# A change to a kernel

A Trainium2 kernel in Tile. Each change is traced through the code before it is run; then its result is given, and at the end why.

## The inputs

From the reference program:

~~~python
D_MODEL = 1024
BATCH = 1
SEQ = 2048
DEPTH = 1
DEC_BATCH = 8
DEC_SEQ = 1
PAST_LEN = 2048
PAGE_SIZE = 128
D_A = 512
HD_A = 64
H_A = D_A // HD_A
KV_A = 2
G_A = H_A // KV_A
WINDOW = 128
N_BUCKETS = 32
MAX_DIST = 128
D_B = 512
H_B = 8
DH_B = D_B // H_B
CHUNK_B = 128
D_C = 512
H_C = 4
DK_TOT = D_C // 2
DK_C = DK_TOT // H_C
DV_C = D_C // H_C
GLA_RANK = 16
GLA_TAU = 16.0
GLA_CHUNK = 64
D_MIX = D_A + D_B + D_C
EPS = 1e-6
NEG = -1e30
SPLITS = [D_A, KV_A * HD_A, KV_A * HD_A, D_A,
          D_B, D_B, D_B,
          DK_TOT, DK_TOT, D_C, D_C, GLA_RANK]
D_IN = sum(SPLITS)
kernel_name = "hymba_swa_gmlp_gla_step"
_first_inputs = setup_inputs
_narrow_inputs = setup_inputs
~~~

The reference program's inputs, by name, type and shape:

~~~text
x_prompt: float32 [1, 2048, 1024]
x_sample: float32 [8, 1, 1024]
state_swa_k: float32 [1, 8, 128, 2, 64]
state_swa_v: float32 [1, 8, 128, 2, 64]
state_gla: float32 [1, 8, 4, 64, 128]
rel_bias: float32 [32, 8]
norm_g: float32 [1, 1024]
w_in: float32 [1, 1024, 4368]
sinks: float32 [1, 8]
spatial_w: float32 [1, 8, 128, 128]
spatial_b: float32 [1, 8, 128]
chunk_ln_g: float32 [1, 512]
chunk_ln_b: float32 [1, 512]
gla_w_up: float32 [1, 16, 256]
gla_b_up: float32 [1, 256]
gla_norm_g: float32 [1, 512]
w_out: float32 [1, 1536, 1024]
final_norm_g: float32 [1024]
~~~

## The kernel

This version passes the check below. Parts that the changes do not touch are left out, as marked.

~~~python
import math
from contextlib import ExitStack
import concourse.bass as bass
import concourse.tile as tile
from concourse import mybir
from concourse._compat import with_exitstack
from concourse.masks import make_identity
F32 = mybir.dt.float32
F16 = mybir.dt.float16
BF16 = mybir.dt.bfloat16
I32 = mybir.dt.int32
U32 = mybir.dt.uint32
AF = mybir.ActivationFunctionType
ALU = mybir.AluOpType
AX = mybir.AxisListType
PSUM = bass.MemoryType.PSUM
DRAM = bass.MemoryType.DRAM
SEQ = 2048
NB = 8
DM = 1024
DMIX = 1536
EPS = 1e-6
NCH = 8
CT = SEQ // NCH
NTILE = SEQ // 128
# ... lines 26 to 36 left out
def hybrid_step_kernel(ctx: ExitStack, tc: tile.TileContext, I, O):
    nc = tc.nc
    V, S, G, PE, SP = nc.vector, nc.scalar, nc.gpsimd, nc.tensor, nc.sync
    cst = ctx.enter_context(tc.tile_pool(name="cst", bufs=1))
    sm = ctx.enter_context(tc.tile_pool(name="sm", bufs=4))
    hp_ = ctx.enter_context(tc.tile_pool(name="hT", bufs=8))
    sl_ = ctx.enter_context(tc.tile_pool(name="slot", bufs=4))
    one = ctx.enter_context(tc.tile_pool(name="one", bufs=1))
    wk = ctx.enter_context(tc.tile_pool(name="wk", bufs=2))
    psp = ctx.enter_context(tc.tile_pool(name="psp", bufs=3, space=PSUM))
    psm = ctx.enter_context(tc.tile_pool(name="psm", bufs=5, space=PSUM))
    dr = ctx.enter_context(tc.tile_pool(name="dr", bufs=1, space=DRAM))
    cnt = [0]
    ONE = ("sinkc", "selc", "sw0", "sla", "slx", "sqd", "ski", "spr")
    WB = {"ph": 1, "yy": 6}
    def nm(s):
        cnt[0] += 1
        return f"{s}_{cnt[0]}"
    def small(shape, dt=F32, tag=None):
        w = 1
        for d in shape[1:]:
            w *= d
        return sm.tile(shape, dt, tag=tag or f"sm{w}", name=nm("sm"), bufs=1 if tag in ONE else 8 if w <= 16 else 4)
    def pbank():
        return psp.tile([128, 512], F32, tag="pp", name=nm("pp"))
    def mbank():
        return psm.tile([128, 512], F32, tag="mx", name=nm("mx"))
    def hbuf(shape, dt):
        return hp_.tile(shape, dt, tag="hT", name=nm("hb"))
    def slot(shape, dt):
        return sl_.tile(shape, dt, tag="slot", name=nm("sl"))
    def w4(tag, shape, dt=F32):
        return wk.tile(shape, dt, tag=tag, name=nm(tag), bufs=WB.get(tag, 2))
    y_d = dr.tile([SEQ + NB, DMIX], F32, name="y_d")
    e_d = dr.tile([8, ETAB], F32, name="e_d")
    hs_d = dr.tile([16, DM], F16, name="hs_d")
    ys_d = dr.tile([16, DMIX], F16, name="ys_d")
    sp_d = dr.tile([NB, DIN], F32, name="sp_d")
    w_in = I["w_in"][0]
    w_out = I["w_out"][0]
    xp = I["x_prompt"][0]
    xs = I["x_sample"].rearrange("b t d -> (b t) d")
    ident = cst.tile([128, 128], F32, name="ident")
    ones = cst.tile([128, 128], F32, name="ones")
    upm = cst.tile([128, 128], F32, name="upm")
    gcol = cst.tile([128, 8], F32, name="gcol")
    gmax2 = cst.tile([128, 1], F32, name="gmax2")
    sinkb = cst.tile([128, 8], F32, name="sinkb")
    hs = cst.tile([128, 8, 16], F16, name="hs")
    LR = cst.tile([128, NTILE, 16], F32, name="LR")
    invs = cst.tile([128, 16], F32, name="invs")
# ... lines 88 to 124 stand in the diff
    INVI = {}
    def prep_slice(name, idx, cols, stage, dst, junk):
        n = sum(w for _, w in cols)
        inv = invs[:, idx:idx + 1]
        INVI[name] = inv
        st = {}
        def load():
            sg = stage()
            st["sg"] = sg
            c = 0
            for off, w in cols:
                for i, (ap, k0, k1) in enumerate(sg):
                    SP.dma_start(out=ap[:, :, c:c + w],
                                 in_=w_in[k0 * 128:k1 * 128, off:off + w].rearrange("(k p) n -> p k n", p=128))
                c += w
        def sq():
            st["dst"] = dst()
            SL[name] = st["dst"]
            acc = small([128, len(st["sg"])])
            for i, (ap, k0, k1) in enumerate(st["sg"]):
                jk = st["dst"][:, 0, k0:k1, :].bitcast(BF16)
                S.activation(out=jk, in_=ap, func=AF.Square, accum_out=acc[:, i:i + 1])
# ... lines 147 to 156 stand in the diff
        def split(a, b):
            def f():
                for ap, k0, k1 in st["sg"]:
                    for k in range(max(a, k0), min(b, k1)):
                        src = ap[:, k - k0, :]
                        hi = st["dst"][:, 0, k, :]
                        lo = st["dst"][:, 1, k, :]
                        gk = st["gs"][:, k:k + 1]
                        S.activation(out=hi, in_=src, func=AF.Copy, scale=gk)
                        V.scalar_tensor_tensor(out=lo, in0=src, scalar=gk, in1=hi, op0=ALU.mult, op1=ALU.subtract)
            return f
        return [load, sq, split(0, 4), split(4, 8)]
    def stage_h(n):
        def f():
            return [(hbuf([128, 4, n], F32), 0, 4), (hbuf([128, 4, n], F32), 4, 8)]
        return f
    def stage_slot(n):
        def f():
            return [(slot([128, 8, n], F32), 0, 8)]
        return f
    def dst_slot(n):
        return lambda: slot([128, 2, 8, n], F16)
    def dst_one(n):
        return lambda: one.tile([128, 2, 8, n], F16, tag="s1", name=nm("s1"))
    hT = {}
    xst = {}
    def h_alloc(c):
        hT[c] = hbuf([128, 2, 8, CT], F16)
    def x_bufs(j):
        if "buf" not in xst:
            xst["buf"] = slot([128, 4096], F32)
        b = xst["buf"][:, j * 2048:(j + 1) * 2048]
        return b[:, 0:DM], b[:, DM:2 * DM].bitcast(F16).rearrange("p (a b) -> p a b", a=2)
    def x_load(t):
# ... lines 191 to 202 stand in the diff
    def h_tile(t):
        c, j = divmod(t, 2)
        if j == 0:
            h_alloc(c)
        xt, xh = x_bufs(j)
        norm_split(xt, xh, 128)
        for hl in range(2):
            SP.dma_start_transpose(out=hT[c][:, hl, :, j * 128:(j + 1) * 128], in_=xh[:, hl, :])
    def hs_prep():
        xt, xh = x_bufs(0)
        xt, xh = xt[:NB], xh[:NB]
        SP.dma_start(out=xt, in_=xs)
        norm_split(xt, xh, NB)
        for hl in range(2):
            SP.dma_start(out=hs_d[hl * 8:(hl + 1) * 8, :], in_=xh[:, hl, :])
        SP.dma_start_transpose(out=hs, in_=hs_d)
    PASSES = ((0, 0), (0, 1), (1, 0))
    def mm_col(name, c0, m, c):
        ps = pbank()
        w, h = SL[name], hT[c]
        n = 0
        for k in range(8):
            for wl, hl in PASSES:
                PE.matmul(ps[:m, :CT], w[:, wl, k, c0:c0 + m], h[:, hl, k, :], start=(n == 0), stop=(n == 23))
                n += 1
        return ps
    def mm_tok(name, c0, n_, c, j):
        ps = pbank()
# ... lines 231 to 241 left out
    def sample_proj(name, n, outs, keep=None):
        w = SL[name]
        nt = (n + 127) // 128
        ps = mbank()
        for ct in range(nt):
# ... lines 247 to 253 left out
        col = keep if keep is not None else sm.tile([128, 4, 8], F32, tag="scol", name=nm("scol"), bufs=2)
        tmp = sm.tile([128, 4, 8], F32, tag="stmp", name=nm("stmp"), bufs=2)
        pv = ps.rearrange("p (a b) -> p a b", b=16)
        inv = INVI[name]
        S.activation(out=tmp[:, :nf, :], in_=pv[:, :nf, 8:16], func=AF.Copy, scale=inv)
        V.scalar_tensor_tensor(out=col[:, :nf, :], in0=pv[:, :nf, 0:8], scalar=inv, in1=tmp[:, :nf, :],
                               op0=ALU.mult, op1=ALU.add)
        if n % 128:
            m = n % 128
            S.activation(out=tmp[:m, nf, :], in_=pv[:m, nf, 8:16], func=AF.Copy, scale=inv[:m])
            V.scalar_tensor_tensor(out=slr, in0=pv[:m, nf, 0:8], scalar=inv[:m], in1=tmp[:m, nf, :],
                                   op0=ALU.mult, op1=ALU.add)
# ... lines 266 to 273 left out
    def startup_consts():
# ... lines 275 to 278 left out
        V.tensor_reduce(out=gm, in_=gcol, axis=AX.X, op=ALU.max, apply_absolute_value=True)
        ps = mbank()
        PE.matmul(ps[:1, 0:128], gm, ident, start=True, stop=True)
        m1 = small([1, 1])
        V.tensor_reduce(out=m1, in_=ps[:1, 0:128], axis=AX.X, op=ALU.max)
# ... lines 284 to 286 left out
        V.tensor_copy(out=g1, in_=ps2[:, 0:1])
        V.tensor_tensor(out=gmax2, in0=g1, in1=g1, op=ALU.mult)
    def late_consts():
# ... lines 290 to 293 left out
        relx = sm.tile([33, 8], F32, tag="relx", name="relx", bufs=1)
# ... lines 295 to 298 left out
        ps = mbank()
        PE.matmul(ps[:8, :ETAB], relx, oh, start=True, stop=True)
        et = w4("yy", [8, ETAB])
        V.tensor_copy(out=et, in_=ps[:8, :ETAB])
# ... lines 303 to 323 left out
        V.tensor_scalar(out=cS, in0=INVI["A0"], scalar1=INVI["A1"], scalar2=0.125 / (QS * QS), op0=ALU.mult, op1=ALU.mult)
        V.tensor_scalar(out=hgA, in0=INVI["A2"], scalar1=0.5, scalar2=None, op0=ALU.mult)
        V.tensor_scalar(out=cA, in0=hgA, scalar1=INVI["A1"], scalar2=1.0 / QS, op0=ALU.mult, op1=ALU.mult)
# ... lines 327 to 352 left out
    def unit_va(c, j):
        def f():
            t = 2 * c + j
            ps = mm_tok("A1", 128, 144, c, j)
            vt = sm.tile([128, 2, 2, 64], F16, tag="vt", name=nm("vt"), bufs=5)
# ... lines 358 to 363 left out
            if t == NTILE - 1:
# ... lines 365 to 382 left out
    def unit_gate(name, hg, c, j):
        def f():
# ... lines 385 to 388 left out
            V.scalar_tensor_tensor(out=g, in0=g, scalar=1.0, in1=ps, op0=ALU.add, op1=ALU.mult)
        return f
    ast = {}
    def a_scores(n, hb):
        def f():
            c, j = divmod(n, 2)
            W = 256 if n else 128
# ... lines 396 to 398 left out
            for pr in range(2):
# ... lines 400 to 407 left out
                V.scalar_tensor_tensor(out=L[:, 2 * pr:2 * pr + 2, :], in0=pv, scalar=cS,
                                       in1=BM["t"][:, h0:h0 + 2, 256 - W:256], op0=ALU.mult, op1=ALU.add)
        return f
    def a_soft(n, hb):
        def f():
# ... lines 413 to 415 left out
            V.tensor_reduce(out=mx, in_=L, axis=AX.X, op=ALU.max)
# ... lines 417 to 419 left out
            V.tensor_scalar(out=nb, in0=m2, scalar1=-1.0, scalar2=PBIAS, op0=ALU.mult, op1=ALU.add)
            sd = small([128, 4])
            V.tensor_tensor(out=sd, in0=sk, in1=nb, op=ALU.add)
            den = small([128, 4])
            for i in range(4):
                S.activation(out=L[:, i, :], in_=L[:, i, :], func=AF.Exp, bias=nb[:, i:i + 1],
                             accum_out=den[:, i:i + 1])
# ... lines 427 to 431 left out
    def a_split(n, hb):
        def f():
            st = ast[n, hb]
            L = st["L"]
            W = 256 if n else 128
# ... lines 437 to 440 left out
            V.tensor_tensor(out=den2, in0=st["den"], in1=st["es"], op=ALU.add)
            if hb == 0:
                rc = sm.tile([128, 8], F32, tag="rc", name=nm("rc"), bufs=3)
# ... lines 444 to 448 left out
            nt = 4 * (W // 128)
            PT = w4("pt", [128, 2, nt, 128], F16)
# ... lines 451 to 484 left out
    def consts_B():
# ... lines 486 to 489 left out
        wsT["bs"] = sm.tile([128, 8], F32, tag="bs", name="bs", bufs=1)
# ... lines 491 to 495 left out
        SP.dma_start(out=bsr, in_=I["spatial_b"][0])
        for q in range(2):
            ps = mbank()
            for i in range(4):
                PE.transpose(ps[:, i * 128:(i + 1) * 128], ws[:, 4 * q + i, :], ident)
            V.tensor_tensor(out=wsT["w"][:, 4 * q:4 * q + 4, :], in0=ps.rearrange("p (a b) -> p a b", a=4),
                            in1=upm.unsqueeze(1).to_broadcast([128, 4, 128]), op=ALU.mult)
        ps = mbank()
        PE.transpose(ps[:, 0:8], bsr, ident[:8, :8])
        V.tensor_copy(out=wsT["bs"], in_=ps[:, 0:8])
    vf = {}
    def unit_vb(c, j):
        def f():
            ps = mm_tok("B0", 0, 512, c, j)
            if j == 0:
                vf[c] = w4("kk", [128, 2, 512])
            S.activation(out=vf[c][:, j, :], in_=ps, func=AF.Copy, scale=INVI["B0"])
        return f
    def unit_ub(c, j):
        def f():
            ps = mm_tok("B2", 0, 512, c, j)
            g = Gt[2 * c + j]
            V.tensor_tensor(out=g, in0=ps, in1=g, op=ALU.mult)
        return f
    def ln_stats(src, p, nt):
        mv = small([p, nt, 2])
        for j in range(nt):
# ... lines 523 to 532 stand in the diff
        def f():
            r, nmr = ln_stats(vf[c], 128, 2)
            for j in range(2):
                S.activation(out=vf[c][:, j, :], in_=vf[c][:, j, :], func=AF.Identity, scale=r[:, j:j + 1],
                             bias=nmr[:, j:j + 1])
        return f
    def b_aff(c):
        def f():
            for j in range(2):
                V.tensor_tensor(out=vf[c][:, j, :], in0=vf[c][:, j, :], in1=wsT["g"], op=ALU.mult)
                V.tensor_tensor(out=vf[c][:, j, :], in0=vf[c][:, j, :], in1=wsT["b"], op=ALU.add)
        return f
    yB = {}
    def b_mix(c, hb):
        def f():
            if hb == 0:
                yB[c] = w4("Lp", [128, 2, 512])
            ps = mbank()
            pv = ps.rearrange("p (a b) -> p a b", a=4)
            for i in range(4):
                h = 4 * hb + i
                PE.matmul(pv[:, i, :], wsT["w"][:, h, :], vf[c][:, :, h * 64:(h + 1) * 64], start=True, stop=True)
            t = w4("yy", [128, 4, 128])
            V.tensor_tensor(out=t, in0=pv, in1=wsT["bs"][:, 4 * hb:4 * hb + 4].unsqueeze(2).to_broadcast([128, 4, 128]),
                            op=ALU.add)
            for j in range(2):
                cs = slice(hb * 256, hb * 256 + 256)
# ... lines 560 to 572 left out
    def c0_up(g):
        def f():
# ... lines 575 to 581 left out
            for hp in range(2):
                ps = mbank()
                PE.matmul(ps, wup[:, hp * 128:(hp + 1) * 128], lrT, start=True, stop=True)
                V.tensor_scalar(out=bh[g][:, hp, :], in0=ps, scalar1=bup[:, hp:hp + 1], scalar2=None, op0=ALU.add)
# ... lines 586 to 596 left out
    def c0_scan(g):
        def f():
            V.scalar_tensor_tensor(out=c0[g], in0=bh[g], scalar=0.0, in1=c0[g], op0=ALU.min, op1=ALU.subtract)
            for hp in range(2):
                for i in range(4):
                    bs_ = slice(i * 128, i * 128 + 128)
                    V.tensor_tensor_scan(out=bh[g][:, hp, bs_], data0=ones, data1=c0[g][:, hp, bs_], initial=0.0,
                                         op0=ALU.mult, op1=ALU.add)
# ... lines 605 to 618 left out
    def consts_C():
# ... lines 620 to 624 left out
        V.tensor_tensor(out=Fs, in0=Bl, in1=Bm, op=ALU.subtract)
        V.tensor_tensor(out=Fs[:, :, 0:15], in0=Fs[:, :, 0:15], in1=Bm[:, :, 1:16], op=ALU.add)
        S.activation(out=Fs, in_=Fs, func=AF.Exp, scale=1.0 / 16.0)
        V.tensor_scalar(out=cq, in0=INVI["C0"], scalar1=0.125, scalar2=None, op0=ALU.mult)
# ... lines 629 to 683 left out
    def c_out(c, j):
        def f():
# ... lines 686 to 697 left out
                    if n:
                        PE.matmul(pv[:, hp, :], QKc[c][rows, 0, hp, sl], gl["Sh"][rows, hp, :], start=False, stop=True)
            ps = mbank()
            pd = ps[:, 0:256].rearrange("p (a b) -> p a b", a=2)
            for par in range(2):
                rows = slice(par * 64, par * 64 + 64)
                for hp in range(2):
                    h = 2 * hp + par
                    PE.matmul(pd[rows, hp, :], gl["kT"][j][:, h * 64:(h + 1) * 64], v[:, h * 128:(h + 1) * 128],
                              start=True, stop=True)
            fb = Fs[:, :, n:n + 1].to_broadcast([128, 2, 128])
            if n:
                V.tensor_tensor(out=gl["Z"], in0=pd, in1=gl["Sh"], op=ALU.add)
                V.tensor_tensor(out=gl["Sh"], in0=gl["Z"], in1=fb, op=ALU.mult)
            else:
                V.tensor_tensor(out=gl["Sh"], in0=pd, in1=fb, op=ALU.mult)
            if n == NTILE - 1:
                for par in range(2):
                    SP.dma_start(out=O["gla_state_prompt"][0, 0].rearrange("(a b) d v -> b d a v", b=2)[par],
                                 in_=gl["Sh"][par * 64:par * 64 + 64])
        return f
    def c_norm(c, j):
        def f():
            n = 2 * c + j
            y0, y1 = w4("yy", [128, 512]), w4("yy", [128, 512])
            sq = y0.rearrange("p (a b) -> p a b", a=4)
# ... lines 724 to 734 stand in the diff
            V.scalar_tensor_tensor(out=y0, in0=y1, scalar=hgC, in1=Gt[n],
                                   op0=ALU.mult, op1=ALU.mult)
            SP.dma_start(out=y_d[n * 128:(n + 1) * 128, 1024:1536], in_=y0)
        return f
    def mixC(c):
        return [[c_kT(c)], [c_att(c, 0)], [c_out(c, 0)], [c_norm(c, 0), c_att(c, 1)], [c_out(c, 1)], [c_norm(c, 1)]]
    wo = {}
    wos = cst.tile([128, 2], F32, name="wos")
    fin = {}
    def wo_sum(i):
        def f():
            st = slot([128, 4, DM], F32)
            SP.dma_start(out=st, in_=w_out[i * 512:(i + 1) * 512, :].rearrange("(k p) n -> p k n", p=128))
            if i == 0:
                fin["acc"] = sm.tile([128, 3], F32, tag="woacc", name="woacc", bufs=1)
            S.activation(out=st, in_=st, func=AF.Square, accum_out=fin["acc"][:, i:i + 1])
# ... lines 751 to 761 stand in the diff
            st = slot([128, 4, DM], F32)
            fin["st", i] = st
            SP.dma_start(out=st, in_=w_out[i * 512:(i + 1) * 512, :].rearrange("(k p) n -> p k n", p=128))
        return f
    def wo_split(i, q):
        def f():
            st = fin["st", i]
            w = hbuf([128, 2, 2, DM], F16)
            wo[2 * i + q] = w
            src = st[:, 2 * q:2 * q + 2, :]
            S.activation(out=w[:, 0], in_=src, func=AF.Copy, scale=wos[:, 0:1])
            V.scalar_tensor_tensor(out=w[:, 1], in0=src, scalar=wos[:, 0:1], in1=w[:, 0], op0=ALU.mult, op1=ALU.subtract)
        return f
    def fin_consts():
        fin["g"] = w4("Lp", [128, DM])
        SP.dma_start(out=fin["g"], in_=I["final_norm_g"].partition_broadcast(128))
    FT = {}
    def f_load(t):
        def f():
            F = slot([128, 4096], F32)
            FT[t] = {"y": F[:, 0:1536], "x": F[:, 1536:2560],
                     "h": F[:, 2560:4096].bitcast(F16).rearrange("p (a b) -> p a b", a=2)}
            SP.dma_start(out=FT[t]["y"], in_=y_d[t * 128:(t + 1) * 128, :])
# ... lines 785 to 796 stand in the diff
                               op0=ALU.mult, op1=ALU.subtract)
    def f_prep(t):
        def f():
            d = FT[t]
            d["inv"] = sm.tile([128, 1], F32, tag="finv", name=nm("finv"), bufs=4)
            y_split(d, 128, d["inv"])
            yT = hbuf([128, 2, 12, 128], F16)
            d["yT"] = yT
            for hl in range(2):
# ... lines 806 to 816 stand in the diff
        def f():
            d = FT[t]
            ps = pbank()
            n = 0
            cs = slice(half * 512, half * 512 + 512)
            for k in range(12):
                for hl, wl in PASSES:
                    PE.matmul(ps, d["yT"][:, hl, k, :], wo[k // 2][:, wl, k % 2, cs], start=(n == 0), stop=(n == 35))
                    n += 1
            V.scalar_tensor_tensor(out=d["x"][:, cs], in0=ps, scalar=d["inv"], in1=d["x"][:, cs],
                                   op0=ALU.mult, op1=ALU.add)
            if half == 1:
                final_norm(d["x"], O["y_prompt"][0, t * 128:(t + 1) * 128, :], d["y"][:, 0:1024], 128)
                FT.pop(t)
        return f
    sa = {}
    def sA_load():
        kp, vp = w4("pt", [128, 8, 128]), w4("pt", [128, 8, 128])
        sa["K"], sa["V"] = kp, vp
        for t, nm_, off in ((kp, "state_swa_k", OFF["ka"]), (vp, "state_swa_v", OFF["va"])):
            SP.dma_start(out=t[1:128], in_=I[nm_][0, :, 1:128].rearrange("t s k d -> s t (k d)"))
            SP.dma_start(out=t[0:1], in_=sp_d[:, off:off + 128].unsqueeze(0))
        for nm_, o_, off in (("state_swa_k", "swa_k_sample", OFF["ka"]), ("state_swa_v", "swa_v_sample", OFF["va"])):
            SP.dma_start(out=O[o_][0, :, 0:127].rearrange("t s k d -> t (s k d)"),
                         in_=I[nm_][0, :, 1:128].rearrange("t s k d -> t (s k d)"))
            SP.dma_start(out=O[o_][0, :, 127].rearrange("t k d -> t (k d)"), in_=sp_d[:, off:off + 128])
# ... lines 843 to 872 left out
    def sA_soft():
        pad = sa["qpad"]
        ps = mbank()
# ... lines 876 to 878 left out
        V.scalar_tensor_tensor(out=L, in0=ps[:64, 0:128], scalar=0.125, in1=sa["bias"], op0=ALU.mult, op1=ALU.add)
        mx = small([64, 1])
        V.tensor_reduce(out=mx, in_=L, axis=AX.X, op=ALU.max)
        m2 = small([64, 1])
        V.tensor_tensor(out=m2, in0=mx, in1=sa["sink"], op=ALU.max)
        nb = small([64, 1])
        V.tensor_scalar(out=nb, in0=m2, scalar1=-1.0, scalar2=None, op0=ALU.mult)
        den, es = small([64, 1]), small([64, 1])
        S.activation(out=L, in_=L, func=AF.Exp, bias=nb, accum_out=den)
        S.activation(out=es, in_=sa["sink"], func=AF.Exp, bias=nb)
        d2, r = small([64, 1]), small([64, 1])
        V.tensor_tensor(out=d2, in0=den, in1=es, op=ALU.add)
        V.reciprocal(out=r, in_=d2)
        P = small([64, 128])
        V.tensor_scalar(out=P, in0=L, scalar1=r, scalar2=None, op0=ALU.mult)
        sa["P"] = P
    def sA_pv():
        pad = sa["ppad"]
        ps = mbank()
        PE.transpose(ps[:, 0:64], sa["P"], ident[:64, :64])
        V.tensor_copy(out=pad.rearrange("p (t c) -> p t c", c=72)[:, :, 0:8],
                      in_=ps[:, 0:64].rearrange("p (t c) -> p t c", c=8))
# ... lines 901 to 904 left out
        V.tensor_scalar(out=o1, in0=ps2[:64, 0:64], scalar1=sa["sel"][:, 0:1], scalar2=None, op0=ALU.mult)
        V.scalar_tensor_tensor(out=o2, in0=ps2[:64, 64:128], scalar=sa["sel"][:, 1:2], in1=o1, op0=ALU.mult, op1=ALU.add)
        th = small([64, 64])
        S.activation(out=th, in_=sa["g"], func=AF.Tanh, scale=0.5)
        V.scalar_tensor_tensor(out=th, in0=th, scalar=1.0, in1=sa["g"], op0=ALU.add, op1=ALU.mult)
        y = small([64, 64])
        V.scalar_tensor_tensor(out=y, in0=o2, scalar=0.5, in1=th, op0=ALU.mult, op1=ALU.mult)
        SP.dma_start(out=bass.AP(tensor=y_d.tensor, offset=SEQ * DMIX, ap=[[DMIX, 8], [64, 8], [1, 64]]), in_=y)
    def sB():
        rows = slot([8, 4, 512], F32)
# ... lines 915 to 922 left out
        r, nmr = ln_stats(rows[:, 0:1, :], 8, 1)
        S.activation(out=v, in_=v, func=AF.Identity, scale=r, bias=nmr)
        V.tensor_tensor(out=v, in0=v, in1=wsT["g"][:8], op=ALU.mult)
        V.tensor_tensor(out=v, in0=v, in1=wsT["b"][:8], op=ALU.add)
# ... lines 927 to 929 left out
        V.tensor_tensor(out=m3, in0=v.rearrange("p (a b) -> p a b", a=8),
                        in1=w0[:, 0, :].unsqueeze(2).to_broadcast([8, 8, 64]), op=ALU.mult)
        V.tensor_tensor(out=m3, in0=m3, in1=w0[:, 1, :].unsqueeze(2).to_broadcast([8, 8, 64]), op=ALU.add)
        u = rows[:, 1, :]
        V.scalar_tensor_tensor(out=u, in0=u, scalar=0.5, in1=mixt, op0=ALU.mult, op1=ALU.mult)
        th = rows[:, 3, :]
        S.activation(out=th, in_=g, func=AF.Tanh, scale=0.5)
        V.scalar_tensor_tensor(out=th, in0=th, scalar=1.0, in1=g, op0=ALU.add, op1=ALU.mult)
        V.tensor_tensor(out=u, in0=u, in1=th, op=ALU.mult)
        SP.dma_start(out=y_d[SEQ:SEQ + NB, 512:1024], in_=u)
    sc = {}
    def sC_la():
        ea = cst.tile([128, 2, 8], F32, name="sea")
        l = small([128, 2, 8], tag="sla")
        xx = small([128, 2, 8], tag="slx")
        ps = mbank()
        for hp in range(2):
            PE.matmul(ps[:, hp * 8:hp * 8 + 8], wup[:, hp * 128:(hp + 1) * 128], slr, start=True, stop=True)
            V.tensor_scalar(out=xx[:, hp, :], in0=ps[:, hp * 8:hp * 8 + 8], scalar1=bup[:, hp:hp + 1], scalar2=None,
                            op0=ALU.add)
        S.activation(out=l, in_=xx, func=AF.Abs)
        S.activation(out=l, in_=l, func=AF.Exp, scale=-1.0)
        sc["l"], sc["x"], sc["ea"] = l, xx, ea
    def sC_ln():
        S.activation(out=sc["l"], in_=sc["l"], func=AF.Ln, bias=1.0)
    def sC_exp():
        l, xx, ea = sc["l"], sc["x"], sc["ea"]
        V.scalar_tensor_tensor(out=l, in0=xx, scalar=0.0, in1=l, op0=ALU.min, op1=ALU.subtract)
        S.activation(out=ea, in_=l, func=AF.Exp, scale=1.0 / 16.0)
        ei = cst.tile([128, 2, 8], F32, name="sei")
        S.activation(out=ei, in_=l, func=AF.Exp, scale=-1.0 / 16.0)
        sc["ei"] = ei
    def sC_load():
        big = slot([128, 2, 8, 2, 128], F32)
        sc["S"], sc["v"] = big[:, 0], big[:, 1]
        for e in range(2):
            for a in range(2):
                SP.dma_start(out=sc["S"][e * 64:e * 64 + 64, :, a, :],
                             in_=I["state_gla"][0, :, 2 * a + e].rearrange("t d v -> d t v"))
                SP.dma_start(out=sc["v"][e * 64:e * 64 + 64, :, a, :],
                             in_=bass.AP(tensor=sp_d.tensor, offset=OFF["vc"] + (2 * a + e) * 128,
                                         ap=[[0, 64], [DIN, 8], [1, 128]]))
        vr, gr = small([32, 128]), small([32, 128])
        gnr = small([32, 128])
        sc["vr"], sc["gr"], sc["gn"] = vr, gr, gnr
        SP.dma_start(out=vr, in_=bass.AP(tensor=sp_d.tensor, offset=OFF["vc"], ap=[[DIN, 8], [128, 4], [1, 128]]))
        SP.dma_start(out=gr, in_=bass.AP(tensor=sp_d.tensor, offset=OFF["gc"], ap=[[DIN, 8], [128, 4], [1, 128]]))
        SP.dma_start(out=gnr, in_=bass.AP(tensor=I["gla_norm_g"].tensor, offset=0, ap=[[0, 8], [128, 4], [1, 128]]))
    def sC_mix():
        q, k = scolC[:, 0:2, :], scolC[:, 2:4, :]
        qd = small([128, 2, 8], tag="sqd")
        V.scalar_tensor_tensor(out=qd, in0=q, scalar=0.125, in1=sc["ea"], op0=ALU.mult, op1=ALU.mult)
        ki = small([128, 2, 8], tag="ski")
        V.tensor_tensor(out=ki, in0=k, in1=sc["ei"], op=ALU.mult)
        pr = small([128, 2, 8], tag="spr")
        V.tensor_tensor(out=pr, in0=qd, in1=ki, op=ALU.mult)
        pads = slot([128, 2, 8 * 68], F32)
        G.memset(pads, 0.0)
        for i, src in ((0, qd), (1, pr)):
            pv = pads[:, i, :].rearrange("p (t c) -> p t c", c=68)
            for e in range(2):
                for hp in range(2):
                    o = hp * 34 + e
                    V.tensor_copy(out=pv[e * 64:e * 64 + 64, :, o], in_=src[e * 64:e * 64 + 64, hp, :])
        ps, pa = mbank(), mbank()
        for t in range(8):
            for hp in range(2):
                i = t * 2 + hp
                PE.matmul(ps[:32, 0:128], pads[:, 0, i * 32:(i + 1) * 32], sc["S"][:, t, hp, :],
                          start=(i == 0), stop=(i == 15))
        for i in range(16):
            PE.matmul(pa[:32, 0:1], pads[:, 1, i * 32:(i + 1) * 32], ones[:, 0:1], start=(i == 0), stop=(i == 15))
        at = small([32, 1])
        V.tensor_copy(out=at, in_=pa[:32, 0:1])
# ... lines 1004 to 1014 stand in the diff
        S.activation(out=th, in_=sc["gr"], func=AF.Tanh, scale=0.5)
        V.scalar_tensor_tensor(out=th, in0=th, scalar=1.0, in1=sc["gr"], op0=ALU.add, op1=ALU.mult)
        y2 = small([32, 128])
        V.scalar_tensor_tensor(out=y2, in0=y, scalar=0.5, in1=th, op0=ALU.mult, op1=ALU.mult)
        SP.dma_start(out=bass.AP(tensor=y_d.tensor, offset=SEQ * DMIX + 1024, ap=[[DMIX, 8], [128, 4], [1, 128]]), in_=y2)
    def sC_state():
        k = scolC[:, 2:4, :]
        for hp in range(2):
            eb = sc["ea"][:, hp, :].unsqueeze(2).to_broadcast([128, 8, 128])
            kb = k[:, hp, :].unsqueeze(2).to_broadcast([128, 8, 128])
            V.tensor_tensor(out=sc["S"][:, :, hp, :], in0=sc["S"][:, :, hp, :], in1=eb, op=ALU.mult)
            V.tensor_tensor(out=sc["v"][:, :, hp, :], in0=sc["v"][:, :, hp, :], in1=kb, op=ALU.mult)
            V.tensor_tensor(out=sc["S"][:, :, hp, :], in0=sc["S"][:, :, hp, :], in1=sc["v"][:, :, hp, :], op=ALU.add)
        for e in range(2):
            for a in range(2):
                SP.dma_start(out=O["gla_state_sample"][0, :, 2 * a + e].rearrange("t d v -> d t v"),
                             in_=sc["S"][e * 64:e * 64 + 64, :, a, :])
    def sF_prep():
        F = slot([128, 4096], F32)
        d = {"y": F[:NB, 0:1536], "x": F[:NB, 1536:2560],
             "h": F[:NB, 2560:4096].bitcast(F16).rearrange("p (a b) -> p a b", a=2)}
        sc["F"] = d
        SP.dma_start(out=d["y"], in_=y_d[SEQ:SEQ + NB, :])
        SP.dma_start(out=d["x"], in_=xs)
        d["inv"] = sm.tile([NB, 1], F32, tag="sfinv", name="sfinv", bufs=1)
        y_split(d, NB, d["inv"])
        for hl in range(2):
            SP.dma_start(out=ys_d[hl * 8:(hl + 1) * 8, :], in_=d["h"][:, hl, :])
        yT = sm.tile([128, 12, 16], F16, tag="ysT", name="ysT", bufs=1)
        d["yT"] = yT
        SP.dma_start_transpose(out=yT, in_=ys_d)
    def sF_unit():
        d = sc["F"]
        ps = mbank()
# ... lines 1049 to 1058 left out
        V.tensor_tensor(out=col, in0=pv[:, :, 0:8], in1=tmp, op=ALU.add)
        for half in range(2):
# ... lines 1061 to 1064 left out
            V.scalar_tensor_tensor(out=d["x"][:, cs], in0=p2[:8, :], scalar=d["inv"], in1=d["x"][:, cs],
                                   op0=ALU.mult, op1=ALU.add)
# ... lines 1067 to 1077 left out
    def merge(*seqs):
        n = max((len(s) for s in seqs), default=0)
        out = []
        for i in range(n):
            out.append([f for s in seqs if i < len(s) for f in s[i]])
        return out
    def spread(steps, at, total):
        out = [[] for _ in range(total)]
        for s, i in zip(steps, at):
            out[min(i, total - 1)].append(s)
        return out
    OP = 0
    if True:
# ... lines 1091 to 1115 left out
        def hp_steps(c):
# ... lines 1117 to 1119 left out
            nx = [(lambda t=t: x_load(t)) for t in (a + 2, b + 2) if t < NTILE]
            return [[], [lambda: h_tile(a)], nx[:1], [lambda: h_tile(b)], nx[1:]]
        for c in range(NCH):
# ... lines 1123 to 1127 left out
            extra = []
            if c == 0:
                extra = hp_steps(1) + hp_steps(2) + hp_steps(3)
            elif c <= 4:
                extra = hp_steps(c + 3)
            if c == 4:
                extra = extra + [[hs_prep]]
            if c == 6:
                extra = merge(extra, spread([
# ... lines 1137 to 1139 left out
            if c == 5:
                extra = merge(extra, spread(prB[0], [0, 4, 6, 8], 9))
            if c == 7:
                extra = merge(extra, spread([prB[1][0], prB[1][1], prB[1][2], prB[1][3], prB[2][0]], [0, 7, 8, 8, 8], 9))
            weave(units, merge(side, extra) or [[]])
        for c in range(NCH):
            units = [unit_vb(c, 0), unit_vb(c, 1), unit_gate("B1", hgB, c, 0), unit_gate("B1", hgB, c, 1),
                     unit_ub(c, 0), unit_ub(c, 1)]
            extra = []
# ... lines 1149 to 1156 left out
            if c == 1:
                extra = spread([sA_load, sA_kT], [1, 4], 6)
            if c == 2:
                extra = spread([sA_soft, sA_pv,
# ... lines 1161 to 1163 left out
            if c == 3:
                extra = spread([sB], [2], 6)
            if c == 4:
                extra = spread([alloc_C, c0_up(0), c0_up(1), c0_exp(0), c0_exp(1), c0_ln((0, 1)), c0_scan(0), c0_scan(1)],
                               [0, 0, 1, 2, 3, 4, 5, 5], 6)
            if c == 5:
                extra = spread([c0_up(2), c0_up(3), c0_exp(2), c0_exp(3), sC_la, c0_ln((2, 3)), sC_ln, c0_scan(2),
                                c0_scan(3), sC_exp],
                               [0, 1, 2, 2, 3, 4, 4, 5, 5, 5], 6)
            if c == 6:
                extra = spread([prC[0][0]], [3], 6)
            if c == 7:
                extra = spread([prC[0][1], prC[0][2], prC[0][3], prC[1][0]], [1, 2, 3, 3], 6)
            weave(units, merge(side, extra) or [[]])
        for c in range(NCH):
            if c == 0:
                for s in mixB(NCH - 1):
                    for f in s:
                        f()
                consts_C()
                c_exp(0)()
            units = [unit_qkc(c, 0, 0), unit_qkc(c, 0, 1), unit_qkc(c, 1, 0), unit_qkc(c, 1, 1),
                     unit_vc(c, 0), unit_vc(c, 1), unit_gc(c, 0), unit_gc(c, 1)]
            side = []
            extra = []
            if c == 0:
                def hgc():
                    V.tensor_scalar(out=hgC, in0=INVI["C2"], scalar1=0.5, scalar2=None, op0=ALU.mult)
                extra = spread(prC[1][1:] + [prC[2][0], prC[2][1], hgc, prC[2][2], prC[2][3]], [0, 0, 1, 1, 3, 3, 4, 4], 8)
            else:
                side = mixC(c - 1)
            if c + 1 < NCH:
                extra = merge(extra, spread([c_exp(c + 1)], [7], 8))
            if c == 1:
                extra = merge(extra, spread([
                    lambda: sample_proj("C0", 512, [], keep=scolC),
                    lambda: sample_proj("C1", 512, [(0, 512, OFF["vc"])]),
                    lambda: sample_proj("C2", 512, [(0, 512, OFF["gc"])])], [1, 4, 6], 8))
            if c in (2, 3, 4):
                extra = merge(extra, spread([wo_sum(c - 2)], [3], 8))
            if c in (5, 6, 7):
                i = c - 5
                extra = merge(extra, spread([wo_load(i), wo_split(i, 0), wo_split(i, 1)], [0, 5, 6], 8))
            weave(units, merge(side, extra) or [[]])
# ... lines 1208 to 1230 stand in the diff
        'final_norm_g']
_OUTS = [('y_prompt', (1, 2048, 1024)), ('y_sample', (8, 1, 1024)), ('swa_k_prompt', (1, 1, 128, 2, 64)),
         ('swa_v_prompt', (1, 1, 128, 2, 64)), ('gla_state_prompt', (1, 1, 4, 64, 128)),
         ('swa_k_sample', (1, 8, 128, 2, 64)), ('swa_v_sample', (1, 8, 128, 2, 64)),
         ('gla_state_sample', (1, 8, 4, 64, 128)), ('chunk_v_sample', (1, 8, 1, 512))]
def _consts():
    import numpy as np
    n = np.arange(ETAB)
    dist = 255 - n
    d = np.maximum(dist, 0)
    me = 16
    large = me + (np.log(np.maximum(d, 1) / me) / np.log(128 / me) * (32 - me)).astype(np.int32)
    large = np.minimum(large, 31)
    bucket = np.where(d < me, d, large).astype(np.int32)
    ok = (dist >= 0) & (dist < 128)
    oh = np.zeros((33, ETAB), np.float32)
    oh[bucket[ok], n[ok]] = 1.0
    oh[32, ~ok] = -1e30
    up = np.triu(np.ones((128, 128), np.float32))
    flip = np.ascontiguousarray(np.eye(128, dtype=np.float32)[::-1])
    sel = np.zeros((64, 2), np.float32)
    h = np.arange(64) % 8
    sel[h < 4, 0] = 1.0
    sel[h >= 4, 1] = 1.0
    return {"c_oh": oh, "c_up": up, "c_flip": flip, "c_sel": sel}
def kernel(**inputs):
    import numpy as np
# ... lines 1258 to 1260 left out
    arrays, I, O = {}, {}, {}
    src = {name: np.ascontiguousarray(inputs[name]) for name in _INS}
    src.update(_consts())
    for name, a in src.items():
        arrays[f"in_{name}_dram"] = a
        I[name] = nc.dram_tensor(f"in_{name}_dram", a.shape, mybir.dt.from_np(a.dtype), kind="ExternalInput").ap()
    for i, (name, shape) in enumerate(_OUTS):
        O[name] = nc.dram_tensor(f"out_{i}_dram", shape, F32, kind="ExternalOutput").ap()
# ... lines 1269 to 1272 left out
~~~

## The check

Each version is built for the chip and then run in the instruction-level simulator with its race detector on. The run must end, and the outputs must be finite and agree with the reference within bounds. A version can fail by a data race, a semaphore race, a deadlock, NaN or inf, wrong values, a read of memory that it has not written, or a refusal by the build. The simulator fills memory that was never written with NaN and refuses most reads of bytes that still belong to an earlier tile. Tile gives a tile its slot at its first write; tiles of one tag take their slots in the order in which the code first writes them, while other ready work may be reordered; a deadlock over slots is found when the kernel is built.

## Change 1, to the kernel above

~~~diff
--- before.py
+++ after.py
@@ -88,37 +88,32 @@
     scal = cst.tile([128, 16], F32, name="scal")
     wup = cst.tile([16, 256], F32, name="wup")
     bup = cst.tile([128, 2], F32, name="bup")
-    def rsqrt(v, n):
-        p = v.shape[0]
-        vh = small([p, n])
+    CHB = {1: 10, 2: 3, 4: 4}
+    def chain(p, n):
+        t = sm.tile([p, 8 * n], F32, tag=f"ch{n}", name=nm("ch"), bufs=CHB[n])
+        return [t[:, i * n:(i + 1) * n] for i in range(8)]
+    def rsqrt(ch, n):
+        v, vh, y, b = ch[0], ch[1], ch[2], ch[3]
         V.tensor_scalar(out=vh, in0=v, scalar1=-0.5, scalar2=None, op0=ALU.mult)
-        ti = small([p, n], I32, tag=f"smi{n}")
-        V.tensor_scalar(out=ti, in0=v.bitcast(I32), scalar1=1, scalar2=None, op0=ALU.logical_shift_right)
-        y = small([p, n])
-        V.tensor_scalar(out=y.bitcast(I32), in0=ti, scalar1=-1.0, scalar2=float(0x5F3759DF), op0=ALU.mult, op1=ALU.add)
+        V.tensor_scalar(out=y.bitcast(I32), in0=v.bitcast(I32), scalar1=1, scalar2=None, op0=ALU.logical_shift_right)
+        V.tensor_scalar(out=y.bitcast(I32), in0=y.bitcast(I32), scalar1=-1.0, scalar2=float(0x5F3759DF),
+                        op0=ALU.mult, op1=ALU.add)
         for _ in range(3):
-            b = small([p, n])
             if n == 1:
                 V.scalar_tensor_tensor(out=b, in0=y, scalar=vh, in1=y, op0=ALU.mult, op1=ALU.mult)
             else:
                 V.tensor_tensor(out=b, in0=y, in1=y, op=ALU.mult)
                 V.tensor_tensor(out=b, in0=b, in1=vh, op=ALU.mult)
-            y2 = small([p, n])
-            V.scalar_tensor_tensor(out=y2, in0=b, scalar=1.5, in1=y, op0=ALU.add, op1=ALU.mult)
-            y = y2
+            V.scalar_tensor_tensor(out=y, in0=b, scalar=1.5, in1=y, op0=ALU.add, op1=ALU.mult)
         return y
-    def pow2_scale(T, base_inv, s_out, inv_out):
-        p = T.shape[0]
-        e = small([p, 1], I32, tag="smi1")
-        V.tensor_scalar(out=e, in0=T.bitcast(I32), scalar1=23, scalar2=None, op0=ALU.logical_shift_right)
-        e1 = small([p, 1], I32, tag="smi1")
-        V.tensor_scalar(out=e1, in0=e, scalar1=1.0, scalar2=None, op0=ALU.add)
-        t = small([p, 1], I32, tag="smi1")
-        V.tensor_scalar(out=t, in0=e1, scalar1=1, scalar2=None, op0=ALU.logical_shift_right)
-        si = small([p, 1], I32, tag="smi1")
-        V.tensor_scalar(out=si, in0=t, scalar1=-1.0, scalar2=205.0, op0=ALU.mult, op1=ALU.add)
-        ii = small([p, 1], I32, tag="smi1")
-        V.tensor_scalar(out=ii, in0=t, scalar1=1.0, scalar2=float(base_inv), op0=ALU.mult, op1=ALU.add)
+    def pow2_scale(ch, base_inv, s_out, inv_out):
+        T, e = ch[0].bitcast(I32), ch[1].bitcast(I32)
+        V.tensor_scalar(out=e, in0=T, scalar1=23, scalar2=None, op0=ALU.logical_shift_right)
+        V.tensor_scalar(out=e, in0=e, scalar1=1.0, scalar2=None, op0=ALU.add)
+        V.tensor_scalar(out=e, in0=e, scalar1=1, scalar2=None, op0=ALU.logical_shift_right)
+        si, ii = ch[2].bitcast(I32), ch[3].bitcast(I32)
+        V.tensor_scalar(out=si, in0=e, scalar1=-1.0, scalar2=205.0, op0=ALU.mult, op1=ALU.add)
+        V.tensor_scalar(out=ii, in0=e, scalar1=1.0, scalar2=float(base_inv), op0=ALU.mult, op1=ALU.add)
         V.tensor_scalar(out=s_out.bitcast(I32), in0=si, scalar1=23, scalar2=None, op0=ALU.logical_shift_left)
         V.tensor_scalar(out=inv_out.bitcast(I32), in0=ii, scalar1=23, scalar2=None, op0=ALU.logical_shift_left)
     SL = {}
@@ -147,10 +142,10 @@
             ps = mbank()
             for i in range(len(st["sg"])):
                 PE.matmul(ps[:, 0:1], ones, acc[:, i:i + 1], start=(i == 0), stop=(i == len(st["sg"]) - 1))
-            T = small([128, 1])
-            V.tensor_scalar(out=T, in0=ps[:, 0:1], scalar1=gmax2, scalar2=1e-30, op0=ALU.mult, op1=ALU.max)
-            s = small([128, 1])
-            pow2_scale(T, 39, s, inv)
+            ch = chain(128, 1)
+            V.tensor_scalar(out=ch[0], in0=ps[:, 0:1], scalar1=gmax2, scalar2=1e-30, op0=ALU.mult, op1=ALU.max)
+            s = ch[4]
+            pow2_scale(ch, 39, s, inv)
             gs = sm.tile([128, 8], F32, tag="gs", name=nm("gs"), bufs=3)
             V.tensor_scalar(out=gs, in0=gcol, scalar1=s, scalar2=None, op0=ALU.mult)
             st["gs"] = gs
@@ -191,12 +186,11 @@
         xt, _ = x_bufs(t % 2)
         SP.dma_start(out=xt, in_=xp[t * 128:(t + 1) * 128, :])
     def norm_split(xt, xh, p):
-        ss = small([p, 1])
-        S.activation(out=xh[:, 0, :].bitcast(BF16), in_=xt, func=AF.Square, accum_out=ss)
-        v = small([p, 1])
-        V.tensor_scalar(out=v, in0=ss, scalar1=1.0 / DM, scalar2=EPS, op0=ALU.mult, op1=ALU.add)
-        r = rsqrt(v, 1)
-        rs = small([p, 1])
+        ch = chain(p, 1)
+        S.activation(out=xh[:, 0, :].bitcast(BF16), in_=xt, func=AF.Square, accum_out=ch[4])
+        V.tensor_scalar(out=ch[0], in0=ch[4], scalar1=1.0 / DM, scalar2=EPS, op0=ALU.mult, op1=ALU.add)
+        r = rsqrt(ch, 1)
+        rs = ch[5]
         V.tensor_scalar(out=rs, in0=r, scalar1=1024.0, scalar2=None, op0=ALU.mult)
         S.activation(out=xh[:, 0, :], in_=xt, func=AF.Copy, scale=rs)
         V.scalar_tensor_tensor(out=xh[:, 1, :], in0=xt, scalar=rs, in1=xh[:, 0, :], op0=ALU.mult, op1=ALU.subtract)
@@ -523,10 +517,10 @@
             st6 = small([p, 6])
             V.bn_stats(out=st6, in_=src[:, j, :])
             V.bn_aggr(out=mv[:, j, :], in_=st6)
-        v = small([p, nt])
-        V.tensor_scalar(out=v, in0=mv[:, :, 1], scalar1=EPS, scalar2=None, op0=ALU.add)
-        r = rsqrt(v, nt)
-        nmr = small([p, nt])
+        ch = chain(p, nt)
+        V.tensor_scalar(out=ch[0], in0=mv[:, :, 1], scalar1=EPS, scalar2=None, op0=ALU.add)
+        r = rsqrt(ch, nt)
+        nmr = ch[4]
         V.scalar_tensor_tensor(out=nmr, in0=mv[:, :, 0], scalar=-1.0, in1=r, op0=ALU.mult, op1=ALU.mult)
         return r, nmr
     def b_ln(c):
@@ -724,11 +718,10 @@
             t = y1.rearrange("p (a b) -> p a b", a=4)
             for par in range(2):
                 S.activation(out=sq.rearrange("p (a b) c -> p b a c", b=2)[:, par], in_=ob[n, par], func=AF.Square)
-            ss = small([128, 4])
-            V.tensor_reduce(out=ss, in_=sq, axis=AX.X, op=ALU.add)
-            v = small([128, 4])
-            V.tensor_scalar(out=v, in0=ss, scalar1=1.0 / 128.0, scalar2=EPS, op0=ALU.mult, op1=ALU.add)
-            r = rsqrt(v, 4)
+            ch = chain(128, 4)
+            V.tensor_reduce(out=ch[4], in_=sq, axis=AX.X, op=ALU.add)
+            V.tensor_scalar(out=ch[0], in0=ch[4], scalar1=1.0 / 128.0, scalar2=EPS, op0=ALU.mult, op1=ALU.add)
+            r = rsqrt(ch, 4)
             for par in range(2):
                 rb = r.rearrange("p (a b) -> p b a", b=2)[:, par].unsqueeze(2).to_broadcast([128, 2, 128])
                 V.tensor_tensor(out=t.rearrange("p (a b) c -> p b a c", b=2)[:, par], in0=ob[n, par], in1=rb, op=ALU.mult)
@@ -751,11 +744,10 @@
             if i == 2:
                 ps = mbank()
                 PE.matmul(ps[:, 0:3], ones, fin["acc"], start=True, stop=True)
-                T = small([128, 1])
-                V.tensor_reduce(out=T, in_=ps[:, 0:3], axis=AX.X, op=ALU.add)
-                T2 = small([128, 1])
-                V.tensor_scalar(out=T2, in0=T, scalar1=1e-30, scalar2=None, op0=ALU.max)
-                pow2_scale(T2, 49, wos[:, 0:1], wos[:, 1:2])
+                ch = chain(128, 1)
+                V.tensor_reduce(out=ch[4], in_=ps[:, 0:3], axis=AX.X, op=ALU.add)
+                V.tensor_scalar(out=ch[0], in0=ch[4], scalar1=1e-30, scalar2=None, op0=ALU.max)
+                pow2_scale(ch, 49, wos[:, 0:1], wos[:, 1:2])
         return f
     def wo_load(i):
         def f():
@@ -785,12 +777,11 @@
             SP.dma_start(out=FT[t]["x"], in_=xp[t * 128:(t + 1) * 128, :])
         return f
     def y_split(d, p, inv_out):
-        ss = small([p, 1])
-        S.activation(out=d["h"][:, 0, :].bitcast(BF16), in_=d["y"], func=AF.Square, accum_out=ss)
-        T = small([p, 1])
-        V.tensor_scalar(out=T, in0=ss, scalar1=1e-30, scalar2=None, op0=ALU.max)
-        s, iv = small([p, 1]), small([p, 1])
-        pow2_scale(T, 49, s, iv)
+        ch = chain(p, 1)
+        S.activation(out=d["h"][:, 0, :].bitcast(BF16), in_=d["y"], func=AF.Square, accum_out=ch[4])
+        V.tensor_scalar(out=ch[0], in0=ch[4], scalar1=1e-30, scalar2=None, op0=ALU.max)
+        s, iv = ch[5], ch[6]
+        pow2_scale(ch, 49, s, iv)
         V.tensor_tensor(out=inv_out, in0=iv, in1=wos[:p, 1:2], op=ALU.mult)
         S.activation(out=d["h"][:, 0, :], in_=d["y"], func=AF.Copy, scale=s)
         V.scalar_tensor_tensor(out=d["h"][:, 1, :], in0=d["y"], scalar=s, in1=d["h"][:, 0, :],
@@ -806,11 +797,10 @@
                 SP.dma_start_transpose(out=yT[:, hl], in_=d["h"][:, hl, :])
         return f
     def final_norm(xo, out, junk, p):
-        ss = small([p, 1])
-        S.activation(out=junk, in_=xo, func=AF.Square, accum_out=ss)
-        v = small([p, 1])
-        V.tensor_scalar(out=v, in0=ss, scalar1=1.0 / DM, scalar2=EPS, op0=ALU.mult, op1=ALU.add)
-        r = rsqrt(v, 1)
+        ch = chain(p, 1)
+        S.activation(out=junk, in_=xo, func=AF.Square, accum_out=ch[4])
+        V.tensor_scalar(out=ch[0], in0=ch[4], scalar1=1.0 / DM, scalar2=EPS, op0=ALU.mult, op1=ALU.add)
+        r = rsqrt(ch, 1)
         V.scalar_tensor_tensor(out=junk, in0=xo, scalar=r, in1=fin["g"][:p], op0=ALU.mult, op1=ALU.mult)
         SP.dma_start(out=out, in_=junk)
     def unit_f(t, half):
@@ -1004,11 +994,10 @@
         o = small([32, 128])
         V.scalar_tensor_tensor(out=o, in0=sc["vr"], scalar=at, in1=ps[:32, 0:128], op0=ALU.mult, op1=ALU.add)
         sq = small([32, 128])
-        ss = small([32, 1])
-        S.activation(out=sq, in_=o, func=AF.Square, accum_out=ss)
-        v = small([32, 1])
-        V.tensor_scalar(out=v, in0=ss, scalar1=1.0 / 128.0, scalar2=EPS, op0=ALU.mult, op1=ALU.add)
-        r = rsqrt(v, 1)
+        ch = chain(32, 1)
+        S.activation(out=sq, in_=o, func=AF.Square, accum_out=ch[4])
+        V.tensor_scalar(out=ch[0], in0=ch[4], scalar1=1.0 / 128.0, scalar2=EPS, op0=ALU.mult, op1=ALU.add)
+        r = rsqrt(ch, 1)
         y = small([32, 128])
         V.scalar_tensor_tensor(out=y, in0=o, scalar=r, in1=sc["gn"], op0=ALU.mult, op1=ALU.mult)
         th = small([32, 128])
@@ -1208,23 +1197,24 @@
         side = mixC(NCH - 1)
         fin_consts()
         f_load(0)()
+        f_load(1)()
         f_prep(0)()
-        f_load(1)()
-        steps = {}
         for t in range(NTILE):
+            if t + 2 < NTILE:
+                f_load(t + 2)()
+            if t + 1 < NTILE and t:
+                f_prep(t + 1)()
             ex = []
             if t == 0:
                 ex = side + [[f_prep(1)]]
-            else:
-                ex = ([[f_load(t + 1)], [f_prep(t + 1)]] if t + 1 < NTILE else [])
             if t == 2:
-                ex = ex + [[sC_load]]
+                ex = [[sC_load]]
             if t == 3:
-                ex = ex + [[sC_mix], [sC_state]]
+                ex = [[sC_mix], [sC_state]]
             if t == 5:
-                ex = ex + [[sF_prep]]
+                ex = [[sF_prep]]
             if t == 7:
-                ex = ex + [[sF_unit]]
+                ex = [[sF_unit]]
             weave([unit_f(t, 0), unit_f(t, 1)], ex or [[]])
 _INS = ['x_prompt', 'x_sample', 'state_swa_k', 'state_swa_v', 'state_gla', 'rel_bias', 'norm_g', 'w_in', 'sinks',
         'spatial_w', 'spatial_b', 'chunk_ln_g', 'chunk_ln_b', 'gla_w_up', 'gla_b_up', 'gla_norm_g', 'w_out',
~~~

### Trace

1. The diff, hunk by hunk.
 - Hunk 1: adds `CHB = {1: 10, 2: 3, 4: 4}` and `chain(p, n)`, a tile `[p, 8n]` F32 in pool `sm`, tags `ch1`, `ch2`, `ch4`. `rsqrt` and `pow2_scale` now work in place in slices of it.
 - Hunk 2 (`sq`): `T` and `s` become `ch[0]`, `ch[4]`.
 - Hunk 3 (`norm_split`): ss=`ch[4]`, v=`ch[0]`, rs=`ch[5]`.
 - Hunk 4 (`ln_stats`): nt 1 or 2, nmr=`ch[4]`.
 - Hunk 5 (`c_norm`): n=4, ss=`ch[4]`.
 - Hunk 6 (`wo_sum`): the i==2 branch.
 - Hunk 7 (`y_split`): s=`ch[5]`, iv=`ch[6]`.
 - Hunks 8 and 9: `final_norm` and `sC_mix`.
 - Hunk 10: final phase order. `f_load(0)`, `f_load(1)`, `f_prep(0)` come first; then per t `f_load(t+2)` and `f_prep(t+1)` are written before the unit, outside `weave`.

2. Slices of a chain: `t[:, i * n:(i + 1) * n] for i in range(8)` covers 8n columns, so `ch[0]`..`ch[7]` are in bounds. `rsqrt` uses 0, 1, 2, 3; callers add 4, 5, 6. In `norm_split`, `ch[4]` is read into `ch[0]` before `rsqrt`, and `rs = ch[5]` is distinct from `r = ch[2]`. In `ln_stats`, `nmr = ch[4]` takes `r = ch[2]`; the two returned slices do not overlap.

3. Does in-place `rsqrt` keep its values? `vh = -0.5 v` is float. Then `y = bits(v) >> 1` goes straight to y's int view, and the next line reads and writes the same y: one element per partition (or n), same address, same pattern. Magic minus that integer goes through fp32 as before, with the same rounding. Iteration: `b = y*vh*y`, `y = (b+1.5)*y`, out equal to in1 exactly. For n=4, `b = y*y`, then `b = b*vh`. All overlaps are exact, so an element is written where it was read; the 2-port hazard on partial overlap does not arise. Values are unchanged.

4. `pow2_scale`: `e = T>>23`, `e+1`, `e>>1`, then `si = 205 - e`, `ii = base + e` in `ch[2]`, `ch[3]`. Do `s_out`/`inv_out` collide with those? In `sq`, `s = ch[4]` and inv is in `invs`. In `y_split`, `ch[5]` and `ch[6]`. In `wo_sum`, wos columns. None is `ch[0..3]`. The sum `ch[4]` in `wo_sum` and `y_split` is consumed into `ch[0]` before. Shift instructions keep int32 in and out as before, with the arithmetic and the shift still split. Legal operands on VectorE, all in SBUF.

5. Partial partitions: `chain(p, 1)` with p=8, 32 or 128 under tag `ch1`; a shared tag takes the maximum size, 32 bytes per partition. Never-written slices such as `ch[7]` are never read. `accum_out=ch[4]` is a write into a sub-slice; the old target was a whole tile. The kernel already uses `accum_out=acc[:, i:i + 1]` as a sub-slice, and the Trainium skill's ScalarE activation-tables page says the accumulator sums along the free dim of each instruction. Does a stale `ch[4]` matter? `acc` columns and the old `ss` were never cleared either, so the instruction writes and does not add to old memory.

6. Space: tags `ch1` 10×32, `ch2` 3×64, `ch4` 4×128, 1024 bytes if unpadded, and at most 17 padded slots. Tags `smi1`, `smi2`, `smi4` with 8 slots each disappear (24 slots). `sm1`, `sm2`, `sm4` remain. Growth is nil or small; the total cannot be formed.

7. Slot deadlock on chains: how many live at once? Slots release after their last readers. `ch1` users: `sq`, `norm_split`, `ln_stats` in `sB`, `wo_sum`, `y_split`, `final_norm`, `sC_mix`. In `sq` the last reader of `ch` is `gs`, written in the same function. `norm_split`, `y_split` and `final_norm` also finish within the function. In `sB`, r and nmr are consumed by the next line. So each chain's life ends before a later chain's first write in program order; with in-order first writes no cycle closes from the chains. `ch2`: `b_ln` ends inside itself. `ch4`: `c_norm` ends with the `rb` loop.

8. The old rotation of `small` allowed 8 slots of `sm1`; fewer users now mean less pressure. In the in-order model, can a chain with first write by `S.activation(... accum_out=ch[4])` wait on a slot whose release sits behind it on the scalar queue? Ten-back chain of `norm_split`: its readers are `S.activation(out=xh[:, 0, :], ... scale=rs)` and the V split, all earlier in code. No later-code dependency.

9. Final phase: slots of tag `slot`, `bufs=4`, each 4096 F32 = 16 KiB. Which are live on entry? `wo_load(0..2)` in c=5, 6, 7, each consumed by `wo_split(i,0)` and `(i,1)` in the same c. The x buffers are last read in the A phase, and weight slots C0, C1, C2 are read by matmuls of the C phase, complete in program order; whether `mixC(7)` touches a slot weight: `c_out`, `c_norm` printed use none. So at entry every earlier slot has its last reader earlier in code.

10. Slot allocations in order after entry: F0, F1, then at t=0 F2 (before the unit), t=1 F3, t=2 F4, `sC_load` big, t=3 F5, pads, t=4 F6, t=5 F7, sF, t=6 F8, t=7 F9. Question: does some first write wait for a reader written later? F(t) dies in `final_norm`, in unit_f(t, 1). At t=0 F0, F1, F2 are live: 3. At t=1, F0 is finished: F1, F2, F3. At t=2: F2, F3, F4, three, plus `sC_load` big inside the weave: four. Exactly 4.

11. t=3, before the weave: unit 2 is done in code order, so F2 is dead. F3, F4, F5 and big are live: four. Inside t=3's weave come `sC_mix` and `sC_state`. `sC_mix` does `pads = slot([128, 2, 8 * 68], F32)` and `G.memset(pads, 0.0)`: a fifth slot. Live at that point: F3 (until unit_f(3,1) ends), F4, F5, and big (until `sC_state`, written after `sC_mix`). `pads` must take the first slot freed. Which could free before pads? F3's release needs `final_norm(3)`; F4 needs unit 4; F5 needs unit 5; big needs `sC_state`.

12. Is it a cycle? F3's release depends on unit_f(3,0), unit_f(3,1). Do these depend on pads? `weave` is left out (in lines 1067 to 1077 or elsewhere), so the exact interleave is not visible. With two units and two extra steps, likely order is unit, step, unit, step, putting `pads` before unit_f(3,1). Data-wise, unit_f(3,1) needs `pbank` (3 banks, independent of `sC_mix`, which uses `mbank`), wo and yT. `final_norm(3)` needs a `ch1` slot.

13. Tile allows other ready work to be reordered, so waiting on pads does not necessarily block the units. The blocking risk is tags whose first writes follow code order. `sC_mix` allocates after pads: `mbank` ps, pa; `at`, `o`, `sq`, `ch1` chain, `y`, `th`, `y2`. Its chain's first write, `S.activation(out=sq, in_=o, ... accum_out=ch[4])`, depends on pads through ps. If `sC_mix` precedes unit_f(3,1) in code, `final_norm(3)`'s chain is after `sC_mix`'s chain in tag `ch1`, and ordered first writes make `final_norm(3)` wait for `sC_mix`'s chain. That chain waits for pads, pads waits for a slot, and F3's slot waits for `final_norm(3)`.

14. Can another slot be freed instead? F4 and F5 are released by later `final_norm`s, whose chains come still later in `ch1`. Big is released by `sC_state`'s output DMA, and also `sC_mix` reads `sc["S"]`, with pads as an operand of that matmul. So all four releases sit behind pads: a closed cycle, if `sC_mix` comes before `final_norm(3)` in the code.

15. The old code for comparison at t=3: F3, big, then `f_load(4)` F4, and `sC_mix` pads: at most four. It fitted, as steps `[[f_load],[f_prep],[sC_mix],[sC_state]]`. The prefetch depth by one adds one slot.

16. If instead `weave` put `sC_mix` after unit_f(3,1), F3 would be dead, and pads would be the fourth. Then t=4: `f_load(6)` with F4, F5, F6, fine. At t=5: F5, F6, F7, then sF inside: four; released by `sF_unit` at t=7. At t=6: F6, F7, F8 and sF: four. t=7: F7, F8, F9, sF: four. Those fit. Only t=3 overflows.

17. `weave` placement: its body is not printed. Its uses, `weave(units, merge(side, extra) or [[]])`, interleave steps among units; with 2 units and 2 steps, the first step following both units is improbable, as at c=0 nine steps run beside units that depend on none of them. Tile `hT` (8 buffers) for yT and wo: wo takes 6 and yT(t), yT(t+1) take 2, so `f_prep(t+1)` before unit t fits: 8. At t≥1, yT(t-1) is dead.

18. Weighing. Values, operands and chain lives hold. Slot count at t=3 is five against `bufs=4`, and the `ch1` first-write order ties `final_norm(3)` behind `sC_mix`. Forecast: the build reports a deadlock over slots, the one doubt being the unseen order in `weave`.

Verdict before the run: it deadlocks (chance of passing: 17 in 100).

### Result

The version deadlocked.

~~~text
DeadlockException: Deadlock detected!
Tile sl_1247_10734 (needed by I-10735, InstMemset from kernel.py::977) is waiting for a slot of tag 'slot' of pool 'slot' (bufs=4); all of that tag's slots are held by sl_1221_10435, sl_1228_10545, sl_1235_10655, sl_1239_10670.
If the tiles on a line above must be live at the same time, raise bufs= for their tag or give some of them another tag.
  line 1259, in kernel: with tile.TileContext(nc) as tc:
~~~

## Trying a fix

Steps 11 to 14 found it: sl_1247_10734 is `pads`, first written by I-10735's `G.memset`. Its `bufs=4` slots hold F3, F4, big and F5: sl_1221_10435, sl_1228_10545, sl_1235_10655, sl_1239_10670. The repair must place `final_norm(3)` before `pads`; calling `sC_mix` after the weave guarantees that.

~~~diff
--- before.py
+++ after.py
@@ -1210,6 +1210,4 @@
             if t == 2:
                 ex = [[sC_load]]
-            if t == 3:
-                ex = [[sC_mix], [sC_state]]
             if t == 5:
                 ex = [[sF_prep]]
@@ -1217,4 +1215,7 @@
                 ex = [[sF_unit]]
             weave([unit_f(t, 0), unit_f(t, 1)], ex or [[]])
+            if t == 3:
+                sC_mix()
+                sC_state()
 _INS = ['x_prompt', 'x_sample', 'state_swa_k', 'state_swa_v', 'state_gla', 'rel_bias', 'norm_g', 'w_in', 'sinks',
         'spatial_w', 'spatial_b', 'chunk_ln_g', 'chunk_ln_b', 'gla_w_up', 'gla_b_up', 'gla_norm_g', 'w_out',
~~~

After the t=3 weave F3 is released by earlier code, so F4, F5, big and `pads` make exactly four. `f_load(6)` then follows both `sC_mix` and `sC_state`, whose work frees two slots. Later, F7, F8, F9 and the sample tile also make four. The `ch1` order no longer ties `final_norm(3)` behind `sC_mix`. The remaining risk is a hidden fault in the in-place chains or left-out lines; the printed counts fit, so passing is likely. Chance of passing: 88 in 100.

The patched version passed the check.

The run confirms that the slot deadlock is gone and that no second fault showed; the patched version was not run on a chip. The patch cures the fault for the check and keeps the prefetch at every t. It gives up only the written interleaving of `sC_mix` and `sC_state` with the two units of t=3. At t=5 and t=7 the count fits, so nothing else printed needs mending. Placing `final_norm(3)` before `pads` was one repair and not the only one, as the "must" above has it: the message also names more `bufs` or another tag.

## Why change 1 failed

The deciding rule is the check's own statement that tiles of one tag are first written in code order. It binds `slot`, and through `ch1` it puts the chain of `final_norm(3)` behind that of `sC_mix`. That last link is likely, as no message prints it. Before the change the loop loaded only t+1, and with four steps in its `weave` at t=3 `sC_mix` followed `unit_f(3, 1)`, so F4, `big` and `pads` fitted the four buffers.

On a chip. The build stops while the instructions are being ordered, so no program exists and nothing reaches a chip.

The trace in hindsight. The forecast was right. Steps 11 to 14 decided it, and the patched version bears out step 16's "pads would be the fourth".

Step 1, "per t": at t=0 `f_prep(1)` stays inside `weave`.

Step 7, "no cycle closes from the chains": the `ch1` order is the link that step 13 uses to close the cycle.

Step 10, "Exactly 4": the names put `big` after both units of t=2, so F2 is dead and three are held. Step 16, "F5, F6, F7, then sF inside: four": its single step should likewise follow both units, giving three, which no run printed.

Step 17, "at c=0 nine steps": the printed c=0 cases give 15 and 8, and t=0 gives seven.

The order inside `weave` was a guess from left-out lines. The counter of `nm` settles it: between F5 and `pads` there is room for `f_prep(4)`, one `pp` bank and `qd`, `ki`, `pr`, so `sC_mix` came after `unit_f(3, 0)` and before `unit_f(3, 1)`.

To carry over. When a prefetch is deepened by one tile, recount the live tiles of its tag at every step that also borrows that tag, and check whether every holder's release waits for the borrower, through data or through the first-write order of another tag.
